# A change to a kernel

A Trainium2 kernel in raw Bass. Each change is traced through the code before it is run; then its result is given, and at the end why.

## The inputs

From the reference program:

~~~python
D_MODEL = 1024
BATCH = 1
SEQ = 128
DEPTH = 2
DEC_BATCH = 1
DEC_SEQ = 128
PAST_LEN = 128
GRID_W = 64
N_HEADS = 4
QK_NOPE = 128
QK_ROPE = 64
V_DIM = 128
Q_LORA = 384
KV_LORA = 256
POOL_W = 512
POOL_GROUPS = 4
POOL_WINDOWS = (2, 4, 8, 16)
POOL_CH = POOL_W // POOL_GROUPS
D_MIX = N_HEADS * V_DIM + POOL_W
D_IN = Q_LORA + KV_LORA + QK_ROPE + POOL_W
D_FF = 2816
N_EXPERTS = 8
TOP_K = 2
D_FF_EXPERT = 3584
N_DENSE = (DEPTH + 1) // 2
N_MOE = DEPTH // 2
ROPE_BASE = 10000.0
EPS = 1e-6
Q_BLOCK = 128
kernel_name = "hymba_mla_pool_prefix_dit_step"
_drawn_inputs = setup_inputs
def setup_inputs(seed: int = 0) -> dict:
    key = jax.random.key(seed)
    ks = iter(jax.random.split(key, 32))
    f32 = jnp.float32
    def nrm(shape, fan_in, mult=1.0):
        return jax.random.normal(next(ks), shape, f32) * (mult * fan_in ** -0.5)
    def gain(shape):
        return 1.0 + 0.02 * jax.random.normal(next(ks), shape, f32)
    return {
        "x_prompt": jax.random.normal(next(ks), (BATCH, SEQ, D_MODEL), f32),
        "x_sample": jax.random.normal(next(ks), (DEC_BATCH, DEC_SEQ, D_MODEL), f32),
        "c": jax.random.normal(next(ks), (DEC_BATCH, D_MODEL), f32),
        "cache_ckv": jax.random.normal(next(ks), (DEC_BATCH, DEPTH, PAST_LEN, KV_LORA), f32),
        "cache_kpe": jax.random.normal(next(ks), (DEC_BATCH, DEPTH, PAST_LEN, QK_ROPE), f32),
        "c_ctx": jax.random.normal(next(ks), (D_MODEL,), f32),
        "norm1_g": gain((DEPTH, D_MODEL)),
        "norm2_g": gain((DEPTH, D_MODEL)),
        "w_ada": nrm((DEPTH, D_MODEL, 6 * D_MODEL), D_MODEL, 0.5),
        "b_ada": 0.02 * jax.random.normal(next(ks), (DEPTH, 6 * D_MODEL), f32),
        "w_in": nrm((DEPTH, D_MODEL, D_IN), D_MODEL),
        "q_norm_g": gain((DEPTH, Q_LORA)),
        "kv_norm_g": gain((DEPTH, KV_LORA)),
        "w_uq": nrm((DEPTH, Q_LORA, N_HEADS * (QK_NOPE + QK_ROPE)), Q_LORA),
        "w_ukv": nrm((DEPTH, KV_LORA, N_HEADS * (QK_NOPE + V_DIM)), KV_LORA),
        "w_pool": nrm((DEPTH, POOL_GROUPS, POOL_CH, POOL_CH), POOL_CH),
        "pool_scale": gain((DEPTH, POOL_W)),
        "w_out": nrm((DEPTH, D_MIX, D_MODEL), D_MIX),
        "ffn_w_gate": nrm((N_DENSE, D_MODEL, D_FF), D_MODEL),
        "ffn_w_up": nrm((N_DENSE, D_MODEL, D_FF), D_MODEL),
        "ffn_w_down": nrm((N_DENSE, D_FF, D_MODEL), D_FF),
        "moe_w_router": nrm((N_MOE, D_MODEL, N_EXPERTS), D_MODEL),
        "moe_w_gate": nrm((N_MOE, N_EXPERTS, D_MODEL, D_FF_EXPERT), D_MODEL),
        "moe_w_up": nrm((N_MOE, N_EXPERTS, D_MODEL, D_FF_EXPERT), D_MODEL),
        "moe_w_down": nrm((N_MOE, N_EXPERTS, D_FF_EXPERT, D_MODEL), D_FF_EXPERT),
        "final_norm_g": gain((D_MODEL,)),
    }
def setup_inputs(seed=0):
    import zlib
    import numpy as np
    out = dict(_drawn_inputs(seed))
    spreads = {}
    factors = {'cache_kpe': 3.466,
     'norm1_g': 2.874,
     'norm2_g': 3.145,
     'q_norm_g': 7.433,
     'kv_norm_g': 2.89,
     'pool_scale': 5.742,
     'final_norm_g': 2.796}
    for name, (base, spread) in spreads.items():
        noise = np.random.default_rng([zlib.crc32(name.encode()), seed]).standard_normal(out[name].shape)
        drawn = base * np.exp(spread * noise) if base else spread * noise
        out[name] = __import__('jax').numpy.asarray(drawn.astype(out[name].dtype))
    for name, factor in factors.items():
        out[name] = (out[name] * factor).astype(out[name].dtype)
    return out
~~~

## The kernel

This version passes the check below. Parts that the changes do not touch are left out, as marked.

~~~python
import numpy as np
import concourse.bass as bass
from concourse import mybir
from contextlib import ExitStack
D = 1024
T = 128
DEPTH = 2
PAST = 128
GRID_W = 64
NH = 4
NOPE = 128
ROPE = 64
# ... lines 13 to 19 left out
NE = 8
FE = 3584
EPS = 1e-6
ROPE_BASE = 10000.0
KD = D // 128
# ... lines 25 to 32 left out
SLOTS = 7
SLOT = 2048
PIECE = 1024
# ... lines 36 to 52 stand in the diff
TP = T + 2 * PAD
C_ID, C_ROT, C_COS, C_SIN, C_TRI, C_IOTA, C_CNT = (128 * i for i in range(7))
C_COLS = C_CNT + NG * 128
# ... lines 56 to 69 left out
    half = ROPE // 2
# ... lines 71 to 102 left out
def before_in_bank(m, what):
    def bank(x):
# ... lines 105 to 127 left out
STREAM = stream()
ITEM = {x: n for n, x in enumerate(STREAM)}
N0 = len(STREAM)
MOE0 = -(-N0 // SLOTS) * SLOTS
PIECE0 = [2 * sum(x[0] not in DIRECT for x in STREAM[:n]) for n in range(N0 + 1)]
MP0 = PIECE0[N0]
def first(kind, l, j):
    return PIECE0[ITEM[kind, l, j]]
def end(kind, l, j):
# ... lines 137 to 139 left out
def ada_items(m):
    l, j = divmod(2 * m, 2 * ADA_ITEMS)
    return (l, j), (l, j + 1)
TRANSFERS = {"cache": 3}
_count = [0] * SLOTS
ARRIVED = []
for _n, _x in enumerate(STREAM):
    _count[_n % SLOTS] += 16 * TRANSFERS.get(_x[0], 1)
# ... lines 148 to 181 stand in the diff
    i32 = mybir.dt.int32
    u32 = mybir.dt.uint32
# ... lines 184 to 188 left out
    with ctx:
        place_at = [-(-nc.sbuf_base // 32) * 32]
        def sb(name, *shape, dt=f32):
            t = nc.alloc_sbuf_tensor_at(name, list(shape), dt, offset=place_at[0])
            place_at[0] += -(-4 * int(np.prod(shape[1:])) // 32) * 32
            return t
        def sem(name):
            return ctx.enter_context(nc.semaphore(name))
        ring_at = place_at[0]
        ring = sb("ring", 128, SLOTS, SLOT)
# ... lines 199 to 205 stand in the diff
        ones = sb("ones", 128, 128)
        vecT = sb("vecT", 128, 128 + V_B_ROWS)
# ... lines 208 to 216 left out
        stat = sb("stat", 128, 64)
# ... lines 218 to 220 left out
        w_slot = sb("w_slot", 128, 2, NE + 1)
# ... lines 222 to 238 left out
        at = [0]
# ... lines 240 to 264 left out
        fx = sb("fx", 128, 2, FC // 128, 2, N2, dt=f32r)
        place_at[0] = shared
# ... lines 267 to 290 stand in the diff
        vecT_done, vecT_ready = sem("vecT_done"), sem("vecT_ready")
        xT_done, x_ready = sem("xT_done"), sem("x_ready")
        silu_zero, silu_ready, ada_used = sem("silu_zero"), sem("silu_ready"), sem("ada_used")
        mrow_ready, modT_done, mod_ready, amod_ready = (sem(x) for x in ("mrow_ready", "modT_done", "mod_ready", "amod_ready"))
        sq_ready, ss_done, ms_ready, rt_ready, rs_ready, rs_done = (sem(x) for x in ("sq_ready", "ss_done", "ms_ready", "rt_ready", "rs_ready", "rs_done"))
        rqk_ready, rqk_done = sem("rqk_ready"), sem("rqk_done")
        normed, h_ready, h_last_ready = sem("normed"), sem("h_ready"), sem("h_last_ready")
        hxh_ready, hx_ready = sem("hxh_ready"), sem("hx_ready")
        cacheT_ready, kv_done = sem("cacheT_ready"), sem("kv_done")
        u_ready, sqqk_ready, ssqk_done, kpe_rot_done = (sem(x) for x in ("u_ready", "sqqk_ready", "ssqk_done", "kpe_rot_done"))
        msqk_ready, rtqk_ready, qkvn_ready, kpe_ready = (sem(x) for x in ("msqk_ready", "rtqk_ready", "qkvn_ready", "kpe_ready"))
        qraw_ready, qpe_rot_done, qpe_ready = (sem(x) for x in ("qraw_ready", "qpe_rot_done", "qpe_ready"))
        k_ready, v_ready, s_done, nmx_ready, p_ready, pn_ready = (sem(x) for x in ("k_ready", "v_ready", "s_done", "nmx_ready", "p_ready", "pn_ready"))
        pT_done, pT_low_ready, pT_high_ready, o_done, oh_ready, ol_ready = (sem(x) for x in ("pT_done", "pT_low_ready", "pT_high_ready", "o_done", "oh_ready", "ol_ready"))
        pool_ready, pooledh_ready, pooledl_ready = (sem(x) for x in ("pool_ready", "pooledh_ready", "pooledl_ready"))
        kv_outT_done, kv_out_ready, stored = (sem(x) for x in ("kv_outT_done", "kv_out_ready", "stored"))
        fsg_ready, fh_ready, fxh_ready, fx_ready = (sem(x) for x in ("fsg_ready", "fh_ready", "fxh_ready", "fx_ready"))
        h2T_done, h2_ready, logits_done, sel_ready, rank_done = (sem(x) for x in ("h2T_done", "h2_ready", "logits_done", "sel_ready", "rank_done"))
        e1_ready, top2_ready = sem("e1_ready"), sem("top2_ready")
        P_ready, PT_done, PT_first_ready, PT_last_ready = (sem(x) for x in ("P_ready", "PT_done", "PT_first_ready", "PT_last_ready"))
# ... lines 311 to 318 stand in the diff
        cmb_end, gated_end, xt_end = sem("cmb_end"), sem("gated_end"), sem("xt_end")
        fin_in, yss_ready, yrt_ready, yrs_ready, y_ready = sem("fin_in"), sem("yss_ready"), sem("yrt_ready"), sem("yrs_ready"), sem("y_ready")
        gat_done, xg_first_ready, xg_last_ready = sem("gat_done"), sem("xg_first_ready"), sem("xg_last_ready")
        dve_step, act_step, pool_step = sem("dve_step"), sem("act_step"), sem("pool_step")
        ident = cst[:, C_ID:C_ID + 128]
        class Steps:
            def __init__(self, eng, semaphore):
                self.eng, self.sem, self.n = eng, semaphore, 0
            def __call__(self, instruction):
                self.n += 1
                instruction.then_inc(self.sem, 1)
# ... lines 330 to 336 left out
        def raw_piece(n, half):
            kind, _, j = STREAM[n]
            k, width = shape_of(kind, j)
# ... lines 340 to 367 left out
        def _(sp):
# ... lines 369 to 372 left out
            e_gate = ins["moe_w_gate"].rearrange("l e (k p) n -> (l e) p k n", p=128)
            e_up = ins["moe_w_up"].rearrange("l e (k p) n -> (l e) p k n", p=128)
            e_down = ins["moe_w_down"].rearrange("l e (c p r) n -> (l e) c p r n", p=128, r=2)
            def rows(r, a):
                src = a.rearrange("(r p) -> r p", p=128) if len(a.shape) == 1 else a.rearrange("l (r p) -> (l r) p", p=128)
# ... lines 378 to 382 left out
            for n, (kind, l, j) in enumerate(STREAM):
# ... lines 384 to 395 left out
                elif kind == "ukv":
                    sp.dma_start(slot(n, KK, NH * (NOPE + VD)), w["ukv"][l]).then_inc(s, 16)
                elif kind == "ada":
                    b, half = divmod(j, 2)
                    sp.dma_start(slot(n, KD // 2, ADA_COLS), w["ada"][l][:, half * (KD // 2):(half + 1) * (KD // 2), b * ADA_COLS:(b + 1) * ADA_COLS]).then_inc(s, 16)
                elif kind == "down":
                    k = FC // 128
                    sp.dma_start(slot(n, k, D), w["down"][l // 2][:, j * k:(j + 1) * k, :]).then_inc(s, 16)
                else:
                    a, b = IN_COLS[j] if kind == "in" else (j * 256, (j + 1) * 256)
# ... lines 406 to 443 stand in the diff
                else:
                    sp.wait_ge(pieces_used, MP0)
                load(0, i)
            experts(0)
            sp.wait_ge(over_ready, 1)
            more = sp.value_load(over[0:1, 0:1])
# ... lines 450 to 458 left out
        def _(pool):
# ... lines 460 to 466 left out
            for l in range(DEPTH):
                pool.wait_ge(u_ready, l + 1)
                src = up
                for g, w in enumerate(POOL_WINDOWS):
# ... lines 471 to 476 left out
                    for b in range(2):
                        last = nc.gpsimd.tensor_tensor(poolT[:, g, b * T:(b + 1) * T], dst[:, g, b, PAD - w // 2:PAD - w // 2 + T], cnt, ALU.mult)
                    step(last)
                    for b in range(2):
                        last = nc.gpsimd.tensor_tensor(poolT[:, g, b * T:(b + 1) * T], poolT[:, g, b * T:(b + 1) * T], up[:, g, b, PAD:PAD + T], ALU.subtract)
                    if g == NG - 1:
                        last.then_inc(pool_ready, 1)
# ... lines 484 to 491 stand in the diff
            A = nc.scalar.activation
# ... lines 493 to 642 left out
            A(stat[:, 26:28], stat[:, 24:26], ACT.Exp).then_inc(e1_ready, 1)
            act.wait_ge(e1_ready, 1)
            A(stat[:, 28:29], stat[:, 24:25], ACT.Silu).then_inc(esg_ready, 1)
            act.wait_ge(h2T_done, 1)
            act.dma_start(fin[:, :], ins["final_norm_g"].rearrange("(o n) -> o n", o=1).to_broadcast([128, D])).then_inc(fin_in, 16)
            A(h2[:, 0, 0:512], ps[:, 0, :], ACT.Copy)
            A(h2[:, 0, 512:1024], ps[:, 1, :], ACT.Copy)
            A(h2[:, 1, 0:512], ps[:, 2, :], ACT.Copy)
            A(h2[:, 1, 512:1024], ps[:, 3, :], ACT.Copy).then_inc(h2_ready, 1)
            def take_xg(n):
# ... lines 653 to 664 stand in the diff
                    take_Y(NE * rnd)
# ... lines 666 to 686 stand in the diff
                with act.Fori(1, NE - 1) as e:
                    expert(e)
                expert(NE - 1, ends=True)
            experts(0)
            act.wait_ge(over_ready, 1)
            more = act.value_load(over[0:1, 0:1])
            with act.If(more > 0):
                for rnd in range(1, ROUNDS):
                    experts(rnd)
                act.wait_ge(pieces_used, NE * ROUNDS * E_ITEMS + MP0)
            act.wait_ge(pieces_used, NE * E_ITEMS + MP0)
            take_Y(1, Y_even_end, Y_end, Yh_end)
            for b in range(2):
                for half in range(2):
                    act.wait_ge(xt_end, 2 * b + half + 1)
                    A(squared_x[:, half, :], xt[:, b, 512 * half:512 * (half + 1)], ACT.Square,
                      accum_out=stat[:, 2 * b + half:2 * b + half + 1]).then_inc(yss_ready, 1)
                act.wait_ge(yrt_ready, 2 * b + 1)
                A(rt[:, b:b + 1], rt[:, b:b + 1], ACT.Sqrt, scale=1.0 / D).then_inc(yrt_ready, 1)
        @block.vector
        def _(dve):
            step = Steps(dve, dve_step)
            V = nc.vector
            split = [0]
            AHEAD = PIECES - 1
            def upto(q_end):
                for q in range(split[0], min(q_end, MP0)):
# ... lines 714 to 717 left out
                    V.tensor_tensor(lo, raw, hi, ALU.subtract).then_inc(low_ready, 1)
# ... lines 719 to 934 left out
            for b in range(2):
                last = V.tensor_scalar(oh[:, 0, b, :], oh[:, 0, b, :], stat[:, 52 + b:53 + b], None, ALU.mult)
            step(last)
            for b in range(2):
                last = V.scalar_tensor_tensor(w_slot[:, b, 1:], oh[:, 1, b, :], stat[:, 54 + b:55 + b], oh[:, 0, b, :], ALU.mult, ALU.add)
            step(last)
# ... lines 941 to 947 stand in the diff
                    dve.wait_ge(shift_ready, rnd)
                iota = cst[:, C_IOTA:C_IOTA + CAP]
                for e in range(NE):
# ... lines 951 to 963 stand in the diff
                V.tensor_copy(over[:, :], stat[:, 57:58]).then_inc(over_ready, 1)
            def take_xg(n):
                dve.wait_ge(gat_done, n)
                V.tensor_copy(xg[:, 4:8, :], ps[:, GATHER_BANK + 1, 0:4 * CAP].rearrange("p (k t) -> p k t", k=4)).then_inc(xg_last_ready, 1)
# ... lines 968 to 990 stand in the diff
                    V.scalar_tensor_tensor(gated[:, r % 2, :], ps[:, bank, :], w, gate[:, b, x], ALU.mult, ALU.mult).then_inc(weighted, 1)
                    dve.wait_ge(weighted, 4 * n - 3 + r)
                    V.tensor_tensor(xt[:, b, x], xt[:, b, x], gated[:, r % 2, :], ALU.add).then_inc(summed, 1)
# ... lines 994 to 1019 stand in the diff
                with dve.Fori(1, NE - 1) as e:
                    expert(e)
                expert(NE - 1, ends=True)
            experts(0)
            more = dve.value_load(over[0:1, 0:1])
            with dve.If(more > 0):
# ... lines 1026 to 1032 stand in the diff
                V.tensor_scalar(rt[:, b:b + 1], stat[:, 2 * b:2 * b + 1], stat[:, 2 * b + 1:2 * b + 2], EPS * D, ALU.add, ALU.add).then_inc(yrt_ready, 1)
                dve.wait_ge(yrt_ready, 2 * b + 2)
                V.reciprocal(rt[:, b:b + 1], rt[:, b:b + 1]).then_inc(yrs_ready, 1)
                dve.wait_ge(yrs_ready, b + 1)
                V.scalar_tensor_tensor(yout[:, b, :], xt[:, b, :], rt[:, b:b + 1], fin[:, :], ALU.mult, ALU.mult).then_inc(y_ready, 1)
        @block.tensor
        def _(pe):
            mm = nc.tensor.matmul
            def arrived(kind, l, j):
                n = ITEM[kind, l, j]
                pe.wait_ge(in_slot[n % SLOTS], ARRIVED[n])
# ... lines 1044 to 1319 left out
            for b in range(2):
                last = mm(ps[:, 5, 2 * NE:3 * NE], ones[:, :], oh[:, 2, b, :], start=b == 0, stop=b == 1)
            last.then_inc(rank_done, 1)
            def gather(e):
                for m in range(KD):
                    for b in range(2):
# ... lines 1326 to 1340 stand in the diff
                pe.wait_ge(xg_first_ready, n)
# ... lines 1342 to 1420 stand in the diff
                        expert(e)
                else:
                    with pe.Fori(1, NE - 1) as e:
                        expert(e)
                expert(NE - 1, ends=True)
            experts(0)
            pe.wait_ge(over_ready, 1)
            more = pe.value_load(over[0:1, 0:1])
# ... lines 1429 to 1435 stand in the diff
        "moe_w_router", "moe_w_gate", "moe_w_up", "moe_w_down", "final_norm_g"]
_OUTS = [(1, T, D), (1, T, D), (1, DEPTH, T, KL), (1, DEPTH, T, ROPE)]
# ... lines 1438 to 1453 left out
~~~

## The check

Each version is built for the chip and then run in the instruction-level simulator with its race detector on. The run must end, and the outputs must be finite and agree with the reference within bounds. A version can fail by a data race, a semaphore race, a deadlock, NaN or inf, wrong values, a read of memory that it has not written, or a refusal by the build. The simulator fills memory that was never written with NaN and refuses most reads of bytes that still belong to an earlier tile.

## Change 1, to the kernel above

~~~diff
--- before.py
+++ after.py
@@ -36,17 +36,19 @@
 PIECES = 7
 CAP = 96
 ROUNDS = -(-N2 // CAP)
-E_WIDTH = (512, 512, 512, 256)
-E_COL = (0, 1024, 2048, 3072)
+E_WIDTH = (512, 384)
+E_COL = (0, 2048)
 NSTEP = len(E_WIDTH)
-assert sum(2 * w for w in E_WIDTH) == FE
-UNITS = (tuple((0, u, u) for u in range(4)), tuple((1, u, u) for u in range(4)), ((0, 4, 0), (0, 5, 1), (1, 4, 2), (1, 5, 3)))
-DOWN = ((0, 0, 0, 3, 0), (0, 0, 1, 3, 1), (0, 0, 2, 3, 2), (0, 1, 2, 3, 3),
-        (1, 0, 0, 4, 0), (1, 0, 1, 4, 1), (1, 0, 2, 4, 2), (1, 1, 2, 4, 3),
-        (0, 1, 0, 5, 0), (0, 1, 1, 5, 1), (1, 1, 0, 5, 2), (1, 1, 1, 5, 3))
-TURN_BANK, GATHER_BANK = 6, 0
-COMBINE = ((0, 0, 3), (0, 1, 4), (1, 0, 5), (1, 1, 0))
-PLACES_BANKS = (3, 4, 5, 6)
+SG = CAP // 32
+assert sum(4 * w for w in E_WIDTH) == FE
+GATE_BANKS, UP_BANKS = (0, 1, 2), (3, 4, 5)
+DOWN = ((0, 0, 0, 6, 0), (0, 1, 0, 6, 1), (0, 2, 0, 6, 2), (0, 2, 1, 6, 3),
+        (1, 0, 0, 6, 0), (1, 1, 0, 6, 1), (1, 2, 0, 6, 2), (1, 2, 1, 6, 3),
+        (0, 0, 1, 7, 0), (0, 1, 1, 7, 1), (1, 0, 1, 7, 2), (1, 1, 1, 7, 3))
+GATHER_BANK = 0
+COMBINE = ((0, 0, 6), (1, 0, 7), (0, 1, 6), (1, 1, 7))
+COMBINE_END = ((0, 0, 0), (1, 0, 1), (0, 1, 2), (1, 1, 3))
+PLACES_BANKS = (6, 7)
 X_BANK = {(0, 0): 4, (1, 0): 6, (0, 1): 1, (1, 1): 2}
 GATE_BANK = {(0, 0): 3, (0, 1): 5, (1, 0): 7, (1, 1): 0}
 PAD = 8
@@ -148,34 +150,33 @@
     ARRIVED.append(_count[_n % SLOTS])
 DIRECT_USED = {("cache", 0): 1, ("uq", 0): 2, ("uq", 1): 2, ("ukv", 0): 3, ("pool", 0): 4}
 def expert_items():
-    def gate_up(s):
-        return [("gu", s, j) for j in range(KD * E_WIDTH[s] // 512)]
-    def down(s):
-        return [("d", s, i) for i in range(2 * E_WIDTH[s] // 256)]
-    out = gate_up(0)
-    for s in range(1, NSTEP):
-        gu, d = gate_up(s), down(s - 1)
-        each = len(gu) // len(d)
-        for i in range(len(d)):
-            out += gu[each * i:each * (i + 1)] + [d[i]]
-    return out + down(NSTEP - 1)
+    out = [(what, s, k) for s in range(NSTEP) for k in range(KD) for what in ("g", "u")]
+    return out + [("d", s, i) for s in range(NSTEP) for i in range(4 * E_WIDTH[s] // 256)]
 EXPERT = expert_items()
 E_ITEM = {x: i for i, x in enumerate(EXPERT)}
 E_ITEMS = len(EXPERT)
-GATE_UP = [i for i, x in enumerate(EXPERT) if x[0] == "gu"]
-GATE_UP_END = [max(i for i in GATE_UP if EXPERT[i][1] == s) + 1 for s in range(NSTEP)]
 ESLOTS = 14
-E_PLACE = list(range(E_ITEMS))
-assert (E_PLACE[-1] + 1) % ESLOTS == 0
-E_SLOT = [p % ESLOTS for p in E_PLACE]
-E_FIRST = sum(p < ESLOTS for p in E_PLACE)
-def before_in_slot(i):
-    earlier = [x for x in range(i) if E_SLOT[x] == E_SLOT[i]]
-    return earlier[-1] + 1 if earlier else max(x for x in range(E_ITEMS) if E_SLOT[x] == E_SLOT[i]) + 1 - E_ITEMS
-E_TRANSFERS = {"gu": 2, "d": 1}
-E_ARRIVED = [16 * sum(E_TRANSFERS[EXPERT[x][0]] for x in range(i + 1) if E_SLOT[x] == E_SLOT[i]) for i in range(E_ITEMS)]
-E_PER_SLOT = [max(a for a, x in zip(E_ARRIVED, E_SLOT) if x == s) for s in range(ESLOTS)]
-MOE_ARRIVED = _count + [0] * (ESLOTS - SLOTS)
+RING = ESLOTS * SLOT
+E_SIZE = [SLOT if what == "d" else 4 * E_WIDTH[s] for what, s, _ in EXPERT]
+E_BEGIN = [sum(E_SIZE[:i]) for i in range(E_ITEMS)]
+E_TURNS = sum(E_SIZE) // RING
+assert sum(E_SIZE) == E_TURNS * RING
+assert all(a // RING == (a + n - 1) // RING for a, n in zip(E_BEGIN, E_SIZE))
+E_PLACE = [a % RING for a in E_BEGIN]
+E_FIRST = sum(a < RING for a in E_BEGIN)
+assert E_BEGIN[:E_FIRST] == [SLOT * i for i in range(E_FIRST)]
+E_SECOND = [i for i in range(1, E_ITEMS) if E_PLACE[i - 1] // SLOT == E_PLACE[i] // SLOT]
+def arrival(i):
+    return ESLOTS + E_SECOND.index(i) if i in E_SECOND else E_PLACE[i] // SLOT
+E_SEM = [arrival(i) for i in range(E_ITEMS)]
+SEMS = max(E_SEM) + 1
+def before_in_place(i):
+    def overlaps(x):
+        return E_PLACE[x] < E_PLACE[i] + E_SIZE[i] and E_PLACE[i] < E_PLACE[x] + E_SIZE[x]
+    return max(x for x in range(i - E_ITEMS, i) if overlaps(x % E_ITEMS)) + 1
+E_ARRIVED = [16 * sum(E_SEM[x] == E_SEM[i] for x in range(i + 1)) for i in range(E_ITEMS)]
+E_PER_SEM = [16 * E_SEM.count(x) for x in range(SEMS)]
+MOE_ARRIVED = _count + [0] * (SEMS - SLOTS)
 def program(nc, ins, consts, y_prompt, y_sample, new_ckv, new_kpe):
     f32 = mybir.dt.float32
     f32r = mybir.dt.float32r
@@ -199,7 +200,7 @@
         high = sb("high", 128, PIECES, PIECE, dt=f32r)
         low = sb("low", 128, PIECES, PIECE, dt=f32r)
         assert place_at[0] == ring_at + 4 * ESLOTS * SLOT
-        ering = nc.alloc_sbuf_tensor_at("ering", [128, ESLOTS, SLOT], f32, offset=ring_at)
+        ering = nc.alloc_sbuf_tensor_at("ering", [128, RING], f32, offset=ring_at)
         cst = sb("cst", 128, C_COLS)
         xT = sb("xT", 128, KD, N2)
         sq = sb("sq", 128, KD, N2)
@@ -267,24 +268,22 @@
         h2 = sb("h2", 128, 2, D)
         P = sb("P", 128, NE, 2, CAP)
         PT = sb("PT", 128, NE + 1, 2, 128, dt=f32r)
-        Y = sb("Y", 128, D)
         PT_now = sb("PT_now", 128, 2, 128, dt=f32r)
         Yh = sb("Yh", 128, D, dt=f32r)
         Yl = sb("Yl", 128, D, dt=f32r)
         xg = sb("xg", 128, KD, CAP)
-        hT_first = sb("hT_first", 128, 4, 128)
-        hT_last = sb("hT_last", 128, 4, 64)
-        sg = sb("sg", 128, 2, 512)
-        hm = sb("hm", 128, 2, 512)
+        eT = [sb(f"eT_{s}", 128, SG, E_WIDTH[s] // 32, 32) for s in range(NSTEP)]
+        sg = sb("sg", 128, SG, 512)
         xt = sb("xt", 128, 2, D)
         fin = sb("fin", 128, D)
         assert place_at[0] <= nc.sbuf_usable_end, (place_at[0], nc.sbuf_usable_end)
         yout = h2
         spare = sq[:, :, :].rearrange("p k t -> p (k t)").rearrange("p (r n) -> p r n", r=4)
-        gated, squared_x = spare[:, 0:2, :], spare[:, 2:4, :]
+        gated, hm, squared_x = spare[:, 0:2, :], spare[:, 2:4, :], spare[:, 2:4, :]
+        Yt = cst[:, C_CNT:C_CNT + 512]
         gate = xT[:, :, :].rearrange("p k t -> p (k t)").rearrange("p (b d) -> p b d", b=2)
         ps = ctx.enter_context(nc.psum_tensor("ps", [128, 8, 512], f32))
-        in_slot = [sem(f"in_slot{i}") for i in range(ESLOTS)]
+        in_slot = [sem(f"in_slot{i}") for i in range(SEMS)]
         high_ready, low_ready, pieces_used, direct_used = (sem(x) for x in ("high_ready", "low_ready", "pieces_used", "direct_used"))
         small_in, x_in, router_in = sem("small_in"), sem("x_in"), sem("router_in")
         ones_set, pads_set = sem("ones_set"), sem("pads_set")
@@ -311,8 +310,8 @@
         now_ready = sem("now_ready")
         xt_done, xt_first_ready, xt_last_ready = sem("xt_done"), sem("xt_first_ready"), sem("xt_last_ready")
         gate_done, gate_first_ready, gate_last_ready = sem("gate_done"), sem("gate_first_ready"), sem("gate_last_ready")
-        moe_zero, over_ready, shift_ready = sem("moe_zero"), sem("over_ready"), sem("shift_ready")
-        esg_ready, eh_ready, ehT_done, ehT_first_ready, ehT_last_ready = (sem(x) for x in ("esg_ready", "eh_ready", "ehT_done", "ehT_first_ready", "ehT_last_ready"))
+        over_ready, shift_ready = sem("over_ready"), sem("shift_ready")
+        eg_done, eu_done, esg_ready, eh_ready, eT_ready = (sem(x) for x in ("eg_done", "eu_done", "esg_ready", "eh_ready", "eT_ready"))
         Y_even_ready, Y_ready, Yh_ready, Yl_ready = sem("Y_even_ready"), sem("Y_ready"), sem("Yh_ready"), sem("Yl_ready")
         cmb_done, gated_ready, xt_added = sem("cmb_done"), sem("gated_ready"), sem("xt_added")
         Y_even_end, Y_end, Yh_end, Yl_end, now_end = (sem(x) for x in ("Y_even_end", "Y_end", "Yh_end", "Yl_end", "now_end"))
@@ -406,38 +405,40 @@
                     sp.dma_start(slot(n, KD, b - a), w[kind][l if kind in ("in", "out") else l // 2][:, :, a:b]).then_inc(s, 16)
             def load(e, i):
                 what, s, j = EXPERT[i]
-                width = E_WIDTH[s]
-                arrives = in_slot[E_SLOT[i]]
-                to = ering[:, E_SLOT[i], :]
+                arrives = in_slot[E_SEM[i]]
+                to = ering[:, E_PLACE[i]:E_PLACE[i] + E_SIZE[i]]
                 one = slice(e, e + 1) if isinstance(e, int) else bass.ds(e, 1)
                 if what == "d":
                     src = e_down[one, E_COL[s] // 256 + j, :, :, :].rearrange("o p r n -> (o p) r n")
                     sp.dma_start(to.rearrange("p (r n) -> p r n", r=2), src).then_inc(arrives, 16)
                 else:
-                    k = 512 // width
-                    for half, w in enumerate((e_gate, e_up)):
-                        src = w[one, :, j * k:(j + 1) * k, E_COL[s]:E_COL[s] + 2 * width].rearrange("o p k n -> (o p) k n")
-                        sp.dma_start(to[:, half * SLOT // 2:(half + 1) * SLOT // 2].rearrange("p (k n) -> p k n", k=k), src).then_inc(arrives, 16)
+                    w = {"g": e_gate, "u": e_up}[what]
+                    src = w[one, :, j, E_COL[s]:E_COL[s] + 4 * E_WIDTH[s]].rearrange("o p n -> (o p) n")
+                    sp.dma_start(to, src).then_inc(arrives, 16)
+            def together(i):
+                n = 3 if i + 2 == E_ITEM["d", 0, 0] else 2 if EXPERT[i][0] == "g" else 1
+                return list(range(i, i + n))
+            def load_all(e, begin, end, used):
+                i = begin
+                while i < end:
+                    items = together(i)
+                    sp.wait_ge(pieces_used, used + (MP0 + max(before_in_place(x) for x in items)))
+                    for x in items:
+                        load(e, x)
+                    i = items[-1] + 1
+                assert i == end
             def rest(e, rnd):
-                joined = E_ITEM["d", 0, 0]
-                for i in range(E_FIRST, E_ITEMS):
-                    if i == joined - 1 and i >= E_FIRST:
-                        sp.wait_ge(pieces_used, (e + NE * rnd) * E_ITEMS + (MP0 + max(before_in_slot(i), before_in_slot(joined))))
-                    elif i != joined or i == E_FIRST:
-                        sp.wait_ge(pieces_used, (e + NE * rnd) * E_ITEMS + (MP0 + before_in_slot(i)))
-                    load(e, i)
+                load_all(e, E_FIRST, E_ITEMS, (e + NE * rnd) * E_ITEMS)
             def first_of_next(e, k):
-                for i in range(E_FIRST):
-                    sp.wait_ge(pieces_used, k * E_ITEMS + (MP0 + E_ITEMS + before_in_slot(i)))
-                    load(e, i)
+                load_all(e, 0, E_FIRST, k * E_ITEMS + E_ITEMS)
             def experts(rnd):
                 with sp.Fori(0, NE - 1) as e:
                     rest(e, rnd)
                     first_of_next(e + 1, e + NE * rnd)
                 rest(NE - 1, rnd)
             for i in range(E_FIRST):
-                if E_SLOT[i] < SLOTS:
-                    n = MOE0 + E_SLOT[i] - SLOTS
+                if i < SLOTS:
+                    n = MOE0 + i - SLOTS
                     if n >= N0:
                         n -= SLOTS
                     free(sp, n)
@@ -484,8 +485,6 @@
                     else:
                         step(last)
                     src = dst
-            pool.wait_ge(h2T_done, 1)
-            nc.gpsimd.memset(hm[:, 1, :], 0.0).then_inc(moe_zero, 1)
         @block.scalar
         def _(act):
             step = Steps(act, act_step)
@@ -653,12 +652,11 @@
                 act.wait_ge(gat_done, n)
                 A(xg[:, 0:4, :], ps[:, GATHER_BANK, 0:4 * CAP].rearrange("p (k t) -> p k t", k=4), ACT.Copy).then_inc(xg_first_ready, 1)
             def take_Y(n, even=Y_even_ready, added=Y_ready, high_half=Yh_ready):
-                A(Y[0:CAP, 0:512], ps[0:CAP, 3, :], ACT.Copy).then_inc(even, 1)
-                A(Y[64:CAP, 512:1024], ps[96:128, 3, :], ACT.Copy).then_inc(even, 1)
-                A(Y[0:64, 512:1024], ps[0:64, 5, :], ACT.Copy).then_inc(even, 1)
-                for half in range(2):
-                    act.wait_ge(added, 2 * n - 1 + half)
-                    A(Yh[0:CAP, 512 * half:512 * (half + 1)], Y[0:CAP, 512 * half:512 * (half + 1)], ACT.Copy).then_inc(high_half, 1)
+                A(Yh[0:CAP, 0:512], ps[0:CAP, 6, :], ACT.Copy).then_inc(high_half, 1)
+                A(Yt[0:64, :], ps[0:64, 7, :], ACT.Copy).then_inc(even, 1)
+                A(Yh[64:CAP, 512:1024], ps[96:128, 6, :], ACT.Copy).then_inc(high_half, 1)
+                act.wait_ge(added, n)
+                A(Yh[0:64, 512:1024], Yt[0:64, :], ACT.Copy).then_inc(high_half, 1)
             def experts(rnd):
                 if rnd:
                     act.wait_ge(pieces_used, NE * rnd * E_ITEMS + MP0)
@@ -666,21 +664,16 @@
                 take_xg(NE * rnd + 1)
                 def expert(e, begins=False, ends=False):
                     k = e + NE * rnd
-                    if begins:
-                        act.wait_ge(PT_done, rnd + 1)
-                        for i in (0, 1):
-                            last = A(PT[0:CAP, 2 * i + 1:2 * i + 3, :, :], ps[0:CAP, PLACES_BANKS[i], :].rearrange("p (e b t) -> p e b t", e=2, b=2), ACT.Copy)
-                        last.then_inc(PT_first_ready, 1)
-                    else:
+                    if not begins:
                         act.wait_ge(pieces_used, k * E_ITEMS + MP0)
                         take_Y(k)
                     for s, width in enumerate(E_WIDTH):
-                        act.wait_ge(pieces_used, k * E_ITEMS + (MP0 + GATE_UP_END[s]))
-                        A(sg[:, 0, 0:width], ps[:, 0, 0:width], ACT.Silu)
-                        A(sg[0:64, 1, 0:width], ps[0:64, 2, 0:width], ACT.Silu).then_inc(esg_ready, 1)
-                        act.wait_ge(ehT_done, k * NSTEP + (s + 1))
-                        n = width // 128
-                        A(hT_first[:, 0:n, :], ps[:, TURN_BANK, 0:width].rearrange("p (n t) -> p n t", n=n), ACT.Copy).then_inc(ehT_first_ready, 1)
+                        if begins:
+                            act.wait_ge(PT_done, 2 * rnd + s + 1)
+                            A(PT[0:CAP, 4 * s + 1:4 * s + 3, :, :], ps[0:CAP, PLACES_BANKS[0], :].rearrange("p (e b t) -> p e b t", e=2, b=2), ACT.Copy).then_inc(PT_first_ready, 1)
+                        for g in range(SG):
+                            act.wait_ge(eg_done, (k * NSTEP + s) * SG + (g + 1))
+                            A(sg[:, g, 0:width], ps[:, GATE_BANKS[g], 0:width], ACT.Silu).then_inc(esg_ready, 1)
                     if not ends:
                         take_xg(k + 2)
                 expert(0, begins=True)
@@ -941,7 +934,6 @@
             dve.wait_ge(rank_done, 1)
             step(V.scalar_tensor_tensor(oh[:, 0, :, :], ps[:, 5, 0:16].rearrange("p (b e) -> p b e", b=2), 1.0, oh[:, 2, :, :], ALU.add, ALU.mult))
             step(V.tensor_scalar(oh[:, 0, :, :], oh[:, 0, :, :], -1.0, None, ALU.add))
-            dve.wait_ge(moe_zero, 1)
             def place(rnd):
                 if rnd:
                     V.tensor_scalar(oh[:, 0, :, :], oh[:, 0, :, :], -float(CAP), None, ALU.add).then_inc(shift_ready, 1)
@@ -951,13 +943,9 @@
                     for b in range(2):
                         last = V.tensor_scalar(P[:, e, b, :], iota, oh[:, 0, b, e:e + 1], None, ALU.is_equal)
                     last.then_inc(P_ready, 1)
-            def take_PT(rnd):
-                dve.wait_ge(PT_done, rnd + 1)
-                for i in (2, 3):
-                    last = V.tensor_copy(PT[0:CAP, 2 * i + 1:2 * i + 3, :, :], ps[0:CAP, PLACES_BANKS[i], :].rearrange("p (e b t) -> p e b t", e=2, b=2))
-                last.then_inc(PT_last_ready, 1)
-                dve.wait_ge(PT_first_ready, rnd + 1)
-                dve.wait_ge(PT_last_ready, rnd + 1)
+            def take_PT(rnd, s):
+                dve.wait_ge(PT_done, 2 * rnd + s + 1)
+                V.tensor_copy(PT[0:CAP, 4 * s + 3:4 * s + 5, :, :], ps[0:CAP, PLACES_BANKS[1], :].rearrange("p (e b t) -> p e b t", e=2, b=2)).then_inc(PT_last_ready, 1)
             def count_over():
                 step(V.reduce_max(stat[:, 56:57], ps[:, 5, 16:16 + NE], AX.X))
                 step(V.tensor_scalar(stat[:, 57:58], stat[:, 56:57], OVER_LIMIT, None, ALU.is_gt))
@@ -968,23 +956,18 @@
             def add_Y(e, n, even=Y_even_ready, added=Y_ready, high_half=Yh_ready, low_half=Yl_ready, now=now_ready):
                 places = PT[0:CAP, e, :, :] if isinstance(e, int) else PT[0:CAP, bass.ds(e, 1), :, :].rearrange("p o b t -> p (o b) t")
                 V.tensor_copy(PT_now[0:CAP, :, :], places).then_inc(now, 1)
-                def odd(a, z, half, bank, at):
-                    y = Y[a:z, 512 * half:512 * (half + 1)]
-                    return V.tensor_tensor(y, ps[at:at + z - a, bank, :], y, ALU.add)
-                def low_of(half):
-                    x = slice(512 * half, 512 * (half + 1))
-                    dve.wait_ge(high_half, 2 * n - 1 + half)
-                    V.tensor_tensor(Yl[0:CAP, x], Y[0:CAP, x], Yh[0:CAP, x], ALU.subtract).then_inc(low_half, 1)
-                dve.wait_ge(even, 3 * n - 2)
-                odd(0, CAP, 0, 4, 0).then_inc(added, 1)
-                dve.wait_ge(even, 3 * n - 1)
-                odd(64, CAP, 1, 4, 96)
-                low_of(0)
-                dve.wait_ge(even, 3 * n)
-                odd(0, 64, 1, 5, 64).then_inc(added, 1)
-                low_of(1)
-            def add_up(e, n, combined=cmb_done, weighted=gated_ready, summed=xt_added):
-                for r, (b, half, bank) in enumerate(COMBINE):
+                dve.wait_ge(high_half, 3 * n - 2)
+                V.tensor_tensor(Yl[0:CAP, 0:512], ps[0:CAP, 6, :], Yh[0:CAP, 0:512], ALU.subtract).then_inc(low_half, 1)
+                dve.wait_ge(even, n)
+                V.tensor_tensor(Yt[0:64, :], ps[64:128, 7, :], Yt[0:64, :], ALU.add).then_inc(added, 1)
+                dve.wait_ge(high_half, 3 * n - 1)
+                V.tensor_tensor(Yl[64:CAP, 512:1024], ps[96:128, 6, :], Yh[64:CAP, 512:1024], ALU.subtract)
+                dve.wait_ge(added, n)
+                dve.wait_ge(high_half, 3 * n)
+                V.tensor_tensor(Yl[0:64, 512:1024], Yt[0:64, :], Yh[0:64, 512:1024], ALU.subtract).then_inc(low_half, 1)
+            def add_up(e, n, turns, combined=cmb_done, weighted=gated_ready, summed=xt_added, places=COMBINE):
+                for r in turns:
+                    b, half, bank = places[r]
                     x = slice(512 * half, 512 * (half + 1))
                     w = w_slot[:, b, e:e + 1] if isinstance(e, int) else w_slot[:, b, bass.ds(e, 1)]
                     dve.wait_ge(combined, 4 * n - 3 + r)
@@ -994,26 +977,34 @@
             def experts(rnd):
                 if rnd:
                     add_Y(NE, NE * rnd)
-                    add_up(NE, NE * rnd)
+                    add_up(NE, NE * rnd, range(4))
                 place(rnd)
                 if rnd == 0:
                     count_over()
                 take_xg(NE * rnd + 1)
                 def expert(e, begins=False, ends=False):
                     k = e + NE * rnd
-                    if begins:
-                        take_PT(rnd)
-                    else:
+                    if not begins:
                         add_Y(e, k)
                     for s, width in enumerate(E_WIDTH):
-                        dve.wait_ge(esg_ready, k * NSTEP + (s + 2))
-                        V.tensor_tensor(hm[:, 0, 0:width], sg[:, 0, 0:width], ps[:, 1, 0:width], ALU.mult)
-                        V.tensor_tensor(hm[0:64, 1, 0:width], sg[0:64, 1, 0:width], ps[64:128, 2, 0:width], ALU.mult).then_inc(eh_ready, 1)
-                        if s == 0 and not begins:
-                            add_up(e, k)
-                        dve.wait_ge(ehT_done, k * NSTEP + (s + 1))
-                        n = width // 128
-                        V.tensor_copy(hT_last[:, 0:n, :], ps[:, TURN_BANK + 1, 0:width].rearrange("p (n t) -> p n t", n=n)[:, :, 0:64]).then_inc(ehT_last_ready, 1)
+                        if begins:
+                            take_PT(rnd, s)
+                        else:
+                            add_up(e, k, (2 * s, 2 * s + 1))
+                        for g in range(SG):
+                            n = (k * NSTEP + s) * SG
+                            dve.wait_ge(esg_ready, n + (g + 2))
+                            if g < SG - 1:
+                                dve.wait_ge(eu_done, (k * NSTEP + s) * (SG - 1) + (g + 1))
+                            else:
+                                dve.wait_ge(pieces_used, k * E_ITEMS + (MP0 + E_ITEM["u", s, KD - 1] + 1))
+                            turn = SG * s + g
+                            if turn >= 2 or not begins or rnd:
+                                dve.wait_ge(eT_ready, k * NSTEP * SG + (turn - 1))
+                            V.tensor_tensor(hm[:, turn % 2, 0:width], sg[:, g, 0:width], ps[:, UP_BANKS[g], 0:width], ALU.mult).then_inc(eh_ready, 1)
+                            dve.wait_ge(eh_ready, n + (g + 1))
+                            V.transpose(eT[s][:, g, :, :].rearrange("p (n o) t -> p n o t", o=2),
+                                        hm[:, turn % 2, 0:width].rearrange("p (n r o) -> p n o r", r=32, o=2)).then_inc(eT_ready, 1)
                     if not ends:
                         take_xg(k + 2)
                 expert(0, begins=True)
@@ -1026,7 +1017,7 @@
                 for rnd in range(1, ROUNDS):
                     experts(rnd)
             add_Y(NE, 1, Y_even_end, Y_end, Yh_end, Yl_end, now_end)
-            add_up(NE, 1, cmb_end, gated_end, xt_end)
+            add_up(NE, 1, range(4), cmb_end, gated_end, xt_end, COMBINE_END)
             dve.wait_ge(fin_in, 16)
             for b in range(2):
                 dve.wait_ge(yss_ready, 2 * b + 2)
@@ -1326,15 +1317,20 @@
                         rhs = P[:, e, b, :] if isinstance(e, int) else P[:, bass.ds(e, 1), b, :].rearrange("p o t -> p (o t)")
                         last = mm(ps[:, GATHER_BANK + m // 4, (m % 4) * CAP:(m % 4 + 1) * CAP], h2[:, b, m * 128:(m + 1) * 128], rhs, start=b == 0, stop=b == 1)
                 last.then_inc(gat_done, 1)
-            def combine(n, hidden=None, now=now_ready, added=Y_ready, halves_of_Y=(Yh_ready, Yl_ready), combined=cmb_done):
-                pe.wait_ge(now, n)
-                for r, (b, half, bank) in enumerate(COMBINE):
-                    if hidden is not None and bank == 0:
-                        pe.wait_ge(eh_ready, hidden)
-                    for part, (y, ready) in enumerate(zip((Yh, Yl), halves_of_Y)):
-                        pe.wait_ge(ready, 2 * n - 1 + half)
-                        if half == 0:
-                            pe.wait_ge(added, 2 * n)
+            def combine(n, turns=range(4), now=now_ready, halves_of_Y=(Yh_ready, Yl_ready), combined=cmb_done, weighted=gated_ready, places=COMBINE):
+                for r in turns:
+                    b, half, bank = places[r]
+                    if r == 0:
+                        pe.wait_ge(now, n)
+                    if places == COMBINE:
+                        if r == 2:
+                            pe.wait_ge(weighted, 4 * n - 2)
+                        for ready, parts in zip(halves_of_Y, (3, 2)):
+                            pe.wait_ge(ready, parts * n)
+                    else:
+                        for ready, parts in zip(halves_of_Y, ((1, 3), (1, 2))):
+                            pe.wait_ge(ready, parts[half])
+                    for part, y in enumerate((Yh, Yl)):
                         last = mm(ps[:, bank, :], PT_now[0:CAP, b, :], y[0:CAP, 512 * half:512 * (half + 1)], start=part == 0, stop=part == 1)
                     last.then_inc(combined, 1)
             def wait_xg(n):
@@ -1342,79 +1338,74 @@
                 pe.wait_ge(xg_last_ready, n)
             def experts(rnd):
                 pe.wait_ge(h2_ready, 1)
-                pe.wait_ge(moe_zero, 1)
                 if rnd:
                     combine(NE * rnd)
                     pe.wait_ge(gated_ready, 4 * NE * rnd)
                 pe.wait_ge(P_ready, NE * rnd + 1)
                 gather(0)
-                def turn_places():
-                    pe.wait_ge(over_ready, 1)
-                    for e in range(NE):
+                def turn_places(turn):
+                    if turn:
+                        pe.wait_ge(PT_first_ready, 2 * rnd + 1)
+                        pe.wait_ge(PT_last_ready, 2 * rnd + 1)
+                    for x in range(4):
+                        e = 4 * turn + x
                         pe.wait_ge(P_ready, NE * rnd + e + 1)
                         for b in range(2):
                             c = (2 * (e % 2) + b) * 128
-                            last = nc.tensor.transpose(ps[0:CAP, PLACES_BANKS[e // 2], c:c + 128], P[:, e, b, :], ident)
+                            last = nc.tensor.transpose(ps[0:CAP, PLACES_BANKS[x // 2], c:c + 128], P[:, e, b, :], ident)
                     last.then_inc(PT_done, 1)
                 def expert(e, begins=False, ends=False):
                     k = e + NE * rnd
                     def arrived_e(i):
-                        pe.wait_ge(in_slot[E_SLOT[i]], k * E_PER_SLOT[E_SLOT[i]] + (MOE_ARRIVED[E_SLOT[i]] + E_ARRIVED[i]))
-                        return ering[:, E_SLOT[i], :]
-                    def gate_up(s, j):
-                        i = E_ITEM["gu", s, j]
+                        pe.wait_ge(in_slot[E_SEM[i]], k * E_PER_SEM[E_SEM[i]] + (MOE_ARRIVED[E_SEM[i]] + E_ARRIVED[i]))
+                        return ering[:, E_PLACE[i]:E_PLACE[i] + E_SIZE[i]]
+                    def gate_up(s, kk):
                         width = E_WIDTH[s]
-                        rows = 512 // width
-                        w = arrived_e(i).rearrange("p (t r n) -> p t r n", t=2, r=rows)
-                        for r in range(rows):
-                            kk = j * rows + r
-                            for bank, units in enumerate(UNITS):
-                                for t, u, group in units:
-                                    c, g = divmod(u, 3)
-                                    last = mm(ps[32 * group:32 * group + 32, bank, 0:width], xg[:, kk, 32 * g:32 * g + 32], w[:, t, r, c * width:(c + 1) * width],
+                        i = E_ITEM["g", s, kk]
+                        w = [arrived_e(i + t).rearrange("p (n c r) -> p c n r", c=4, r=64) for t in range(2)]
+                        for g in range(SG):
+                            if kk == 0 and s:
+                                pe.wait_ge(eh_ready, k * NSTEP * SG + ((s - 1) * SG + g + 1))
+                            if kk == 0 and g == SG - 1 and begins and s == 0:
+                                pe.wait_ge(over_ready, 1)
+                            for t, bank in enumerate((GATE_BANKS[g], UP_BANKS[g])):
+                                for c in range(4):
+                                    last = mm(ps[32 * c:32 * c + 32, bank, 0:width].rearrange("p (n r) -> p n r", r=64), xg[:, kk, 32 * g:32 * g + 32], w[t][:, c, :, :],
                                               start=kk == 0, stop=kk == KD - 1)
-                        last.then_inc(pieces_used, 1)
-                    def turn(s):
-                        width = E_WIDTH[s]
-                        pe.wait_ge(eh_ready, k * NSTEP + (s + 1))
-                        for n in range(width // 128):
-                            a = n // 2 * 256 + n % 2
-                            for part in range(2):
-                                last = nc.tensor.transpose(ps[:, TURN_BANK + part, n * 128:(n + 1) * 128], hm[:, part, a:a + 255:2], ident)
-                        last.then_inc(ehT_done, 1)
+                                if g == SG - 1 and t:
+                                    last.then_inc(pieces_used, 2)
+                                elif kk == KD - 1:
+                                    last.then_inc((eg_done, eu_done)[t], 1)
                     def down(s, i):
                         w = arrived_e(E_ITEM["d", s, i]).rearrange("p (r n) -> p r n", r=2)
-                        c, n = divmod(i, E_WIDTH[s] // 256)
                         if i == 0:
-                            pe.wait_ge(ehT_first_ready, k * NSTEP + (s + 1))
-                            pe.wait_ge(ehT_last_ready, k * NSTEP + (s + 1))
-                        for odd, half, g, bank, group in DOWN:
-                            u = 3 * c + g
-                            h = (hT_first[:, 2 * n + odd, 32 * u:32 * u + 32] if u < 4 else hT_last[:, 2 * n + odd, 32 * (u - 4):32 * (u - 4) + 32])
-                            last = mm(ps[32 * group:32 * group + 32, bank, :], h, w[:, odd, 512 * half:512 * (half + 1)],
-                                      start=(s, i) == (0, 0), stop=(s, i) == (NSTEP - 1, 2 * E_WIDTH[s] // 256 - 1))
+                            pe.wait_ge(eT_ready, k * NSTEP * SG + (s * SG + SG))
+                        for n, (odd, g, half, bank, group) in enumerate(DOWN):
+                            begin, end = (n < 4, 4 <= n < 8) if bank == 6 else (True, True)
+                            last = mm(ps[32 * group:32 * group + 32, bank, :], eT[s][:, g, 2 * i + odd, :], w[:, odd, 512 * half:512 * (half + 1)],
+                                      start=(s, i) == (0, 0) and begin, stop=(s, i) == (NSTEP - 1, E_WIDTH[s] // 64 - 1) and end)
                         last.then_inc(pieces_used, 1)
                     wait_xg(k + 1)
-                    for i, (what, s, j) in enumerate(EXPERT):
-                        if what == "gu":
-                            gate_up(s, j)
-                        else:
-                            down(s, j)
-                        if begins and i + 1 == GATE_UP_END[0] // 2:
-                            turn_places()
-                        if i + 1 == GATE_UP_END[0]:
+                    for s in range(NSTEP):
+                        for kk in range(KD):
+                            gate_up(s, kk)
+                            if kk == (3, 1)[s]:
+                                if begins:
+                                    turn_places(s)
+                                else:
+                                    combine(k, (2 * s, 2 * s + 1))
+                    for s in range(NSTEP):
+                        if s == 0:
                             if begins:
-                                pe.wait_ge(PT_first_ready, rnd + 1)
-                                pe.wait_ge(PT_last_ready, rnd + 1)
+                                pe.wait_ge(PT_first_ready, 2 * rnd + 2)
+                                pe.wait_ge(PT_last_ready, 2 * rnd + 2)
                             else:
-                                combine(k, k * NSTEP + 1)
-                            turn(0)
-                            if not begins:
                                 pe.wait_ge(gated_ready, 4 * k)
-                        elif what == "d" and s < NSTEP - 1 and j == 2 * E_WIDTH[s] // 256 - 1:
-                            turn(s + 1)
-                            if s + 1 == NSTEP - 1 and not ends:
-                                gather(e + 1)
+                        for i in range(E_WIDTH[s] // 64):
+                            down(s, i)
+                        if s == 0 and not ends:
+                            pe.wait_ge(eh_ready, k * NSTEP * SG + NSTEP * SG)
+                            gather(e + 1)
                 expert(0, begins=True)
                 if rnd == 0:
                     for e in range(1, NE - 1):
@@ -1429,7 +1420,7 @@
             with pe.If(more > 0):
                 for rnd in range(1, ROUNDS):
                     experts(rnd)
-            combine(1, None, now_end, Y_end, (Yh_end, Yl_end), cmb_end)
+            combine(1, range(4), now_end, (Yh_end, Yl_end), cmb_end, gated_end, COMBINE_END)
 OVER_LIMIT = float(CAP)
 _INS = ["x_prompt", "x_sample", "c", "cache_ckv", "cache_kpe", "c_ctx", "norm1_g", "norm2_g", "w_ada", "b_ada", "w_in",
         "q_norm_g", "kv_norm_g", "w_uq", "w_ukv", "w_pool", "pool_scale", "w_out", "ffn_w_gate", "ffn_w_up", "ffn_w_down",
~~~

### Trace

1. The hunks in order.
 - Constants: two steps of widths 512 and 384, SG = 3, gate banks 0-2, up banks 3-5, down, combine and places banks 6 and 7, a new `COMBINE_END`.
 - Item list: "g", "u", "d" items, byte-packed places in `ering`, four extra arrival semaphores.
 - Buffers: `eT` replaces `hT_first`/`hT_last`; `Y` goes; `hm` moves into `spare`, `Yt` into `cst`.
 - Semaphores: `eg_done`, `eu_done`, `eT_ready` come; `moe_zero` and the `ehT` set go.
 - SP: `load`, `together`, `load_all`. Pool: the memset goes.
 - ACT: `take_Y`, places copies, three silus per step.
 - DVE: `take_PT`, `add_Y`, `add_up` with turns, multiply and transpose, end call with `COMBINE_END`.
 - PE: `combine`, `turn_places`, `gate_up`, `down`, end `combine`.

2. Ring arithmetic. Step 0 has 16 items of 2048, step 1 has 16 of 1536, and there are 8 + 6 "d" items of 2048: 32768 + 24576 + 28672 = 86016 = 3 × 28672. The first turn holds items 0-13 and the second items 14-31; 32768 + 24576 = 57344 ends exactly on a turn. The asserts hold, and `E_ITEMS` is 46. Second-turn places from 4096 in steps of 1536 fall in slots 2,2,3,4,5,5,6,7 and so on, so `E_SECOND` is 17, 21, 25, 29 and `SEMS` is 18. Each slot semaphore gets three transfers per expert, each extra one gets one.

3. Can a load overwrite unread bytes? Item 17 covers 5632-7168, over items 2 and 3; `before_in_place` returns 4. Item 34 covers 4096-6144, over 16 and 17; it returns 18. Item 0 of the next expert overlaps item 32, and the negative index plus 46 gives 33. Pairs run 14, 16, ..., 28, then the triple 30, 31, 32, then singles to 45, so `assert i == end` holds. The triple waits for at most item 14, which PE uses before item 30. No cycle here.

4. `last.then_inc(pieces_used, 2)` credits g and u together after the g=2 up matmul, which is last in order. A wait for an odd count is met at the next even one. The Trainium skill speaks of compute increments of 1 but states no refusal of 2; a small doubt remains.

5. Layout. `"p (n c r) -> p c n r"` puts column 256n + 64c + r at partition group c, column 64n + r. The transpose input `"p (n r o) -> p n o r"` sends column 64n + 2r + o to partition 32c + r, block 2n + o. That is feature 256n + 2(32c + r) + o, and `e_down` holds row 256c + 2p + r at partition p. They agree. The Trainium skill describes the VectorE transpose as 32×32 blocks, which fits this use.

6. PSUM in `down`. Bank 6 starts in entries 0-3, one per quadrant, and entries 4-7 add with `begin` false. Bank 7 uses four separate quadrants. Zero regions do not collide.

7. Hidden reuse. `eg_done` rises 3 per step and `eu_done` 2, as the waits count. `hm[:, turn % 2]` waits `eT_ready` ≥ 6k + turn − 1, which is the transpose two turns back. For step 1, PE waits `eh_ready` 6k + g + 1 before overwriting gate bank g and up bank 3 + g; that also orders ACT's next write of `sg[:, g]`. The gather into banks 0 and 1 waits `eh_ready` 6k + 6. `eT` is rewritten only after DVE passes `high_half`, which ACT gives after all earlier `pieces_used`. These close. In the first expert, banks 2 and 5 wait `over_ready`. The last earlier readers of banks 3 and 4 are partly in left-out lines.

8. Y. ACT reads `ps[96:128, 6, :]` while DVE may read `ps[0:CAP, 6, :]`. These are different quadrants, and the Trainium skill's PSUM page reports such pairs clean. `high_half` rises three times, waited at 3n−2, 3n−1, 3n; `low_half` twice. `combine` waits for 3n and 2n before writing banks 6 and 7. Turn 2 waits `weighted` ≥ 4n − 2, so DVE has finished turns 0 and 1. `down` then waits `gated_ready` 4k. DVE's `add_up` for turns 0 and 1 needs only PE's combine after kk = 3, so nothing cycles.

9. `Yt` lies over the pool counts, last read by Pool in layer 1, long before the experts. `hm` and `squared_x` share rows 2 and 3 of `spare`; ACT squares only after `pieces_used` of the last expert, which follows every transpose. Both close.

10. The end call. DVE runs `add_up(NE, 1, range(4), cmb_end, gated_end, xt_end, COMBINE_END)`, so `summed` is `xt_end`, raised once per r by `V.tensor_tensor(xt[:, b, x], xt[:, b, x], gated[:, r % 2, :], ALU.add).then_inc(summed, 1)`. The unpacking is `b, half, bank = places[r]`. With `COMBINE_END = ((0, 0, 0), (1, 0, 1), (0, 1, 2), (1, 1, 3))` the increments mean:
 - 1: b 0, half 0
 - 2: b 1, half 0
 - 3: b 0, half 1
 - 4: b 1, half 1

11. Does the reader follow that order? ACT is unchanged: `act.wait_ge(xt_end, 2 * b + half + 1)` and then it reads `xt[:, b, 512 * half:512 * (half + 1)]`. Its waits are (0,0) at 1, (0,1) at 2, (1,0) at 3, (1,1) at 4. The old order (0,0), (0,1), (1,0), (1,1) matched it. Now (0,1) needs 3 and waits for 2. At 2, DVE has finished b 1, half 0, and the add that writes `xt[:, 0, 512:1024]` is turn r = 2.

12. Does anything else order them? ACT's earlier end waits are on `pieces_used` and, in `take_Y`, on `Y_end`; both precede `add_up`. Between the two squares of b = 0 ACT waits only on `xt_end`. DVE's turn r = 2 waits `cmb_end` 3 and `gated_end` 3, neither from these ACT reads, and PE's end combine waits on nothing from ACT beyond `Yh_end`. So ACT's Square of `xt[:, 0, 512:1024]` and DVE's in-place add to the same bytes are unordered on every schedule. Reads at (1,0) and (1,1) are covered.

13. Weighing. The missing order on `xt` is certain from printed lines. It would also put a stale half into the sum of squares, but the unordered pair is itself the fault met first. The increment of 2 and the unseen bank 3 and 4 readers are mere possibilities. The forecast is a data race on `xt` in the final normalisation.

Verdict before the run: it fails with a data race (chance of passing: 4 in 100).

### Result

The version failed with a data race.

~~~text
RaceCondition: Single-core race (core 0)
WRITE(xt_87) without proper synchronization with prior op READ(xt_87) which is Activation instruction #380, but this WRITE is only synchronized with Activation instructions through #378.
Prior Instruction I-2331 : ACT Activation wait:S[xt_end]>=2 out=[dt.float32@sq_55_set+1536:[[2048, 128], [1, 512]], dt.float32@stat_67_set+1:[[64, 128], [1, 1]]] in=[dt.float32@xt_87_set+512:[[2048, 128], [1, 512]], 0, 1, 0] func=ActivationFunctionType.Square  update:S[yss_ready]++1
Current Instruction I-3914 : DVE TensorTensor wait:S[gated_end]>=3 out=[dt.float32@xt_87_set+512:[[2048, 128], [1, 512]]] in=[dt.float32@xt_87_set+512:[[2048, 128], [1, 512]], dt.float32@sq_55_set:[[2048, 128], [1, 512]]] op=AluOpType.add  update:S[xt_end]++1
~~~

## Trying a fix

Steps 10 to 12 found it: I-2331, the Square with `xt_end` >= 2, reads `xt` from element 512; I-3914, turn r = 2 of `COMBINE_END` after `gated_end` >= 3, writes there. The repair must make ACT's count follow `COMBINE_END`: b + 2 * half + 1.

~~~diff
--- before.py
+++ after.py
@@ -692,5 +692,5 @@
             for b in range(2):
                 for half in range(2):
-                    act.wait_ge(xt_end, 2 * b + half + 1)
+                    act.wait_ge(xt_end, b + 2 * half + 1)
                     A(squared_x[:, half, :], xt[:, b, 512 * half:512 * (half + 1)], ACT.Square,
                       accum_out=stat[:, 2 * b + half:2 * b + half + 1]).then_inc(yss_ready, 1)
~~~

ACT now waits for 1, 3, 2 and 4 for (0,0), (0,1), (1,0) and (1,1), each the count its own add gives. DVE raises all four before it waits for `yss_ready`, so no cycle arises, and `yss_ready` keeps its order by b. No space or total changes. The race was met in the last turns of the end call, so little remains unseen: wrong values at the final comparison are the main risk. Chance of passing: 93 in 100.

The patched version passed the check.

The run confirms that the new counts close the race and that no second fault stood behind it in the simulator; the patched version was not run on a chip. The patch cures the fault and adds no needless wait: each Square waits for its own add. The Square of (1,0), whose half is ready at 2, still stands in ACT's order behind the Square of (0,1), which now waits for 3; before the patch it waited for 3 itself.

## Why change 1 failed

The rule comes from the code: a reader that counts `xt_end` must wait, for each half, for at least the count that this half's own add gives. In the kernel before the change, `COMBINE` ran (0,0), (0,1), (1,0), (1,1), so `2 * b + half + 1` was that count and protected each Square.

By the code a chip could be harmed too: the Square may read the half before its last addition, and the norm comes out wrong (not run).

The trace in hindsight. Steps 10 to 12 decided it and hold. Step 8 is loose in one place: `weighted` at 4n − 2 shows that turns 0 and 1 have read banks 6 and 7, not that turn 1's add is done. Step 4's doubt about `last.then_inc(pieces_used, 2)` is settled for the build and simulator, since the patched version keeps the line and passes. Step 7's remark on earlier readers of banks 3 and 4 rested partly on left-out lines; the patched version keeps the order there and no race was reported, which settles nothing about a chip.

To carry over. When a change permutes the order in which a loop raises a counted semaphore, recompute for every unchanged reader which piece each count now stands for, here the `xt_end` waits of the Squares; where the readers themselves are then reordered, recompute the `yss_ready` waits behind them too.
